# A change to a kernel

A Trainium2 kernel in raw Bass. Each change is traced through the code before it is run; then its result is given, and at the end why.

## The inputs

From the reference program:

~~~python
D_MODEL = 1024
BATCH = 1
SEQ = 256
DEPTH = 1
N_MOD = 6
EPS = 1e-6
GM_CHUNK = 128
GM_HEAD = 128
GM_GROUPS = D_MODEL // GM_HEAD
GM_WIDTH = GM_GROUPS * GM_HEAD
SSM_INNER = 2 * D_MODEL
SSM_HEAD_DIM = 64
SSM_HEADS = SSM_INNER // SSM_HEAD_DIM
SSM_GROUPS = 8
SSM_STATE = 128
SSM_CONV = 4
SSM_CHUNK = 128
CONV_DIM = SSM_INNER + 2 * SSM_GROUPS * SSM_STATE
D_FF = 4 * D_MODEL
IN_SIZES = (GM_WIDTH, GM_WIDTH, SSM_INNER, CONV_DIM, SSM_HEADS, D_MODEL, D_MODEL)
IN_WIDTH = sum(IN_SIZES)
DEPTH_2 = 2
N_MIXERS = 3
D_FF_2 = 2816
LN_EPS = 1e-5
DEEPNORM_ALPHA = (2 * DEPTH_2) ** 0.25
DEEPNORM_BETA = (8 * DEPTH_2) ** -0.25
A_HEADS = 8
A_HEAD_DIM = D_MODEL // A_HEADS
MOBA_BLOCK = 256
MOBA_TOPK = 3
MOBA_Q_CHUNK = 32
REL_BUCKETS = 32
REL_MAX_EXACT = REL_BUCKETS // 2
REL_MAX_DIST = 128
POOL_WINDOWS = (2, 4, 8, 16)
POOL_GROUP = D_MODEL // len(POOL_WINDOWS)
C_HEADS = 4
C_HEAD_DIM = D_MODEL // C_HEADS
C_CONV = 4
C_CHUNK = 64
_drawn_inputs = setup_inputs
def setup_inputs(seed=0):
    out = dict(first_inputs(seed))
    for name, value in second_inputs(seed + 1).items():
        if name != "x":
            out[name + "_2"] = value
    return out
def setup_inputs(seed=0):
    import zlib
    import numpy as np
    out = dict(_drawn_inputs(seed))
    spreads = {}
    factors = {'b_mod': 3.4,
     'gm_norm_w': 22.004,
     'gm_bs': 4.761,
     'conv_b': 8.0,
     'd_skip': 6.682,
     'ssm_norm_w': 6.571,
     'rel_bias_2': 4.799}
    for name, (base, spread) in spreads.items():
        noise = np.random.default_rng([zlib.crc32(name.encode()), seed]).standard_normal(out[name].shape)
        drawn = base * np.exp(spread * noise) if base else spread * noise
        out[name] = jnp.asarray(drawn.astype(out[name].dtype))
    for name, factor in factors.items():
        out[name] = (out[name] * factor).astype(out[name].dtype)
    return out
~~~

## The kernel

This version passes the check below. Parts that the changes do not touch are left out, as marked.

~~~python
import concourse.bass as bass
from concourse import mybir
from contextlib import ExitStack
F32 = mybir.dt.float32
F32R = mybir.dt.float32r
ACT = mybir.ActivationFunctionType
ALU = mybir.AluOpType
AX = mybir.AxisListType
P = 128
T = 256
TT = T // P
D = 1024
KD = D // P
CHUNK = 512
PANEL = 4 * CHUNK
BANKS = 4
# ... lines 17 to 31 left out
POOL_BLOCKS = (2, 3, 0, 1)
# ... lines 33 to 63 left out
STAGES = (
# ... lines 65 to 71 left out
INDEX = {s[0]: n for n, s in enumerate(STAGES)}
NORMED = ("out", "ff2", "down0", "att_out", "down1", "down2", "pool_out", "down3")
SUMMED_AHEAD = tuple(n for n in NORMED if n not in ("out", "att_out", "pool_out"))
WIDE = ("ff1", "gu0", "gu1", "gu2", "gu3")
LONG = ("ff2", "down0", "down1", "down2", "down3")
# ... lines 77 to 84 left out
def panels_of(stage):
    name, kb, groups, kind = stage
    return len(DENSE) if kind == "plan" else kb * groups // 4
def before(sem, stage):
    mixed = 4 if sem == "operand" else 0
# ... lines 90 to 97 left out
    for stage, g, p in DENSE[KD:]:
# ... lines 99 to 110 left out
def taken_count(stage, g, h):
    return 2 * GROUP_ORDER[stage].index(g) + h + 1
# ... lines 113 to 128 left out
def two_blocks(nc, panels, x_in, c_in, cols_in, heads_in, ws_in, bs_in, wdt_in, rel_in, onehot_in, inv_in,
               skew, cum_rows, out):
    ctx = ExitStack()
    with ctx:
# ... lines 133 to 138 left out
        XS = sb("XS", [P, KD, 2, T])
        st = sb("st", [P, 4, T])
# ... lines 141 to 228 left out
        banks = ctx.enter_context(nc.psum_tensor("banks", [P, 2 * BANKS, CHUNK], F32))
# ... lines 230 to 234 left out
        panel_hi, panel_lo, half_used = sem("panel_hi"), sem("panel_lo"), sem("half_used")
# ... lines 236 to 239 left out
        bank_done, bank_x = sem("bank_done"), sem("bank_x")
        act_step = sem("act_step")
        vec_step = sem("vec_step")
        S = {n: sem(n) for n in (
            "params_loaded c_loaded late_loaded consts_ready c_spread late_panel c_kept c_silu c_rowed c_moved scales_raised "
            "v_folded x_folded x_log rel_hi rel_split v_log mod_used mod_taken ws_loaded dt_got silu_done mix_sum "
            "norm_whole norm_squares stat_log mean_sum x_early squares stat_sums stat_var stat_root stat_mean norm_part norm_centred norm_y norm_hi norm_lo norm_x "
            "ident_r_ready "
            "sgu_vn sgu_vt sgu_vcopy sgu_mix sgu_y sgu_hi sgu_lo ws_masked "
            "wdt_hi wdt_lo dt_raw dt_y dt_exp dt_one dt_ln dt_ea dt_a bs_clear bs_rounded bs_split y_log cum_done cum_got cum_copied cum_stored decay_gaps "
            "cb_done cb_copied xt_done xdt_done exp_done causal_clear causal_set m_done y_done y_skip "
            "y_gated y_sq y_added y_sums y_var y_root y_f y_hi y_lo "
            "rest_kept x_first rel_loaded rel_masked rev_done rev_copied rev_other rev_stored near_loaded "
            "conv_first conv_tap tiny_set v_copied s_done s_biased s_max p_exp p_norm "
            "pt_done pt_copied o_done o_hi o_lo "
            "pool_hi pool_lo pool_f pads_clear pool_block pool_kept pool_y_hi pool_y_lo inv_loaded x_stored").split()}
        block = ctx.enter_context(nc.Block())
        xb = XS[:, :, 0, :]
        sq = XS[:, :, 1, :]
        c_late = xbc[:, 16:20, :].rearrange("p b t -> p (b t)")
        causal = part[:, :, :].rearrange("p a t -> p (a t)")[:, 0:3 * P]
        ev8 = ev[:, :, :, :].rearrange("p a b t -> p (a b) t")
        def decay(n):
# ... lines 263 to 268 left out
        def stat_bank(stage):
            if stage in ("x", "v"):
                return {"x": 4, "v": 7}[stage]
            return BANKS * ((FIRST_GROUP[INDEX[stage] + 1] - 1) % 2)
        att_group = FIRST_GROUP[INDEX["att_out"]] % 2
# ... lines 274 to 280 left out
        def att_half(i):
            return FIRST_PANEL[INDEX["vals"]] + i // 2, i % 2
        POOLED = FIRST_PANEL[INDEX["pool_group"]]
        def pool_bank(n, b):
            return BANKS * ((FIRST_GROUP[INDEX["pool_group"]] + n) % 2) + b
# ... lines 286 to 301 left out
        def by_bank(s, g):
            return STAGES[s][0] in NORMED and isinstance(g, int) and g == STAGES[s][2] - 1
        def bank_count(s, b):
            return (BANKS - 1) * NORMED.index(STAGES[s][0]) + b + 1
# ... lines 306 to 316 left out
        def raw_place(q):
            whole = PLAN.index(DENSE[q]) if q < len(DENSE) else q + MODS
            return whole % RAW, q % SPLIT, whole // RAW
        def through(s, g):
            kb = STAGES[s][1]
            if STAGES[s][0] == "att_out":
                return FIRST_PANEL[s] + 3 + g
            return FIRST_PANEL[s] + (2 * g + 2 if kb == 8 else -(-kb * (g + 1) // 4))
        def run(eng, s, split, take_up):
            kb, n, kind = STAGES[s][1:4]
            if kb == 8:
                def body(g, u, turn):
                    split(*ahead(s, g, u, turn, 0))
                    last = kind in URGENT and isinstance(g, int) and g == n - 1
                    if last and STAGES[s][0] in NORMED:
                        take_up(s, g, (FIRST_GROUP[s] + u) % 2)
                    elif last:
# ... lines 334 to 341 left out
            for q in range(FIRST_PANEL[s], FIRST_PANEL[s + 1]):
                a = q + SPLIT
                last = q == FIRST_PANEL[s + 1] - 1
                alone = last and STAGES[s][0] in NORMED
                if a < PANELS and not alone:
                    split(a, a % RAW, a % SPLIT, raw_turn(a), halves=(0,) if last else (0, 1))
                for g in range(n):
                    if through(s, g) == q + 1:
# ... lines 350 to 352 left out
        def split_after(split, stage_name, half):
            q = FIRST_PANEL[INDEX[stage_name] + 1] - 1 + SPLIT
# ... lines 355 to 357 left out
        def _(sp):
            sp.dma_start(c_one[:, :], c_in).then_inc(S["c_loaded"], 16)
            sp.dma_start(rel[0:32, :], rel_in).then_inc(S["rel_loaded"], 16)
            sp.dma_start(onehot[:, :], onehot_in).then_inc(S["rel_loaded"], 16)
            for b in range(0, KD, 2):
                sp.dma_start(xb[:, b:b + 2, :], x_in[:, b:b + 2, :]).then_inc(x_landed[b // 2], 16)
            for r in range(RAW):
                sp.dma_start(raw[:, r, :], panels[r]).then_inc(loaded[r], 16)
                if r == 0:
                    sp.dma_start(cols[:, :], cols_in).then_inc(S["params_loaded"], 16)
            for q in range(RAW, len(PLAN) + RAW):
                name, g, p = PLAN[q - RAW]
                if name == "mod":
                    sp.wait_ge(S["mod_used"], g + 1)
                else:
                    sp.wait_ge(panel_lo, 2 * (AT[name, g, p] + 1))
                sp.dma_start(raw[:, q % RAW, :], panels[q]).then_inc(loaded[q % RAW], 16)
            def refill(n, r):
                sp.wait_ge(panel_lo, 2 * (RAW * n + r - RAW - MODS + 1))
                sp.dma_start(raw[:, r, :], panels[RAW * n + r]).then_inc(loaded[r], 16)
            whole = PANELS + MODS
            with sp.Fori(len(PLAN) // RAW + 1, whole // RAW) as n:
                for r in range(RAW):
                    refill(n, r)
            for q in range(whole // RAW * RAW, whole):
                refill(q // RAW, q % RAW)
            for g in range(4):
                sp.wait_ge(S["norm_x"], KD * 5 + 2 * (g + 1))
                two = slice(2 * g, 2 * g + 2)
                sp.dma_start(out[:, two, :], xb[:, two, :]).then_inc(S["x_stored"], 16)
            sp.wait_ge(S["x_stored"], 64)
        @block.gpsimd
        def _(pool):
            pool.memset(ident[:, :], 0.0).then_inc(S["consts_ready"], 1)
            pool.memset(ones[:, :], 1.0).then_inc(S["consts_ready"], 1)
            pool.memset(mean_w[:, :], 1.0 / D).then_inc(S["consts_ready"], 1)
            pool.memset(gmean_w[:, :], 1.0 / T).then_inc(S["consts_ready"], 1)
            pool.memset(tri[:, :], 1.0).then_inc(S["consts_ready"], 1)
            pool.wait_ge(S["consts_ready"], 5)
            pool.affine_select(out=ident[:, :], in_=ident[:, :], compare_op=ALU.not_equal, fill=1.0,
# ... lines 398 to 404 left out
            pool.wait_ge(half_used, 2 * KD - 2)
# ... lines 406 to 423 left out
            pool.tensor_tensor(bs_r[32:33, :], bs[32:33, :], bs_r[32:33, :], ALU.subtract).then_inc(S["bs_split"], 1)
# ... lines 425 to 436 left out
            def y_lo(g):
                two = slice(2 * g, 2 * g + 2)
                pool.wait_ge(S["y_hi"], g + 1)
                pool.tensor_tensor(YB[:, two, 1, :], xbc[:, two, :], YB[:, two, 0, :], ALU.subtract)\
# ... lines 441 to 475 left out
            pool.wait_ge(half_used, 2 * FIRST_PANEL[INDEX["out"]])
# ... lines 477 to 480 left out
            def add_first_group(n):
                k = n - 2
                done = BANKS * SUMMED_AHEAD.index(NORMED[k])
                pool.wait_ge(taken, FIRST_GROUP[INDEX[NORMED[k]]] + 1)
# ... lines 485 to 496 left out
            pool.wait_ge(half_used, 2 * FIRST_PANEL[INDEX["ff1"]])
# ... lines 498 to 502 left out
            for i in range(6):
                if NORMED[i + 2] in SUMMED_AHEAD:
                    add_first_group(4 + i)
                if NORMED[i + 2] == "down2":
                    pool.wait_ge(half_used, 2 * FIRST_PANEL[INDEX["pool_in"]])
                    pool.memset(pu[:, :, 0:PAD], 0.0).then_inc(S["pads_clear"], 1)
                    pool.memset(pw[:, :, 0:PAD], 0.0).then_inc(S["pads_clear"], 1)
                if i < 5:
                    pool.wait_ge(S["norm_lo"], KD * (4 + i))
                for m in range(KD if i < 5 else 0):
                    at = COLS["ln_b"] + KD * i + m
                    pool.tensor_scalar(xb[:, m, :], xb[:, m, :], cols[:, at:at + 1], None, ALU.add)\
                        .then_inc(S["norm_x"], 1)
        @block.tensor
        def _(pe):
            def products(group_u, q, panel_slot, operand, k, starts, stops, chunks=range(4), ready=None, rounded=None, each=None,
                         blocks=range(BANKS), wide=False):
                def wide_product(b, c):
                    bank, at, kk = banks[:, BANKS * group_u + b, :], c * CHUNK + b * P, k + c - chunks[0]
                    pe.matmul(bank, w_hi[:, panel_slot, at:at + P], operand[:, kk, :, :].rearrange("p a t -> p (a t)"),
                              start=starts and c == chunks[0], stop=False)
                    return pe.matmul(bank[:, 0:T], w_lo[:, panel_slot, at:at + P], operand[:, kk, 0, :], start=False,
                                     stop=stops and c == chunks[-1])
                def product(b, c):
                    if wide:
# ... lines 528 to 530 left out
                    kk = k + c - chunks[0]
                    if ready is not None and b == 0:
                        ready(kk + 1)
                    pe.matmul(acc, w_lo[:, panel_slot, at:at + P], operand[:, kk, 0, :],
                              start=starts and c == chunks[0], stop=False)
                    pe.matmul(acc, w_hi[:, panel_slot, at:at + P], operand[:, kk, 1, :], start=False, stop=False)
                    return pe.matmul(acc, w_hi[:, panel_slot, at:at + P], operand[:, kk, 0, :],
                                     start=False, stop=stops and c == chunks[-1])
                def whole_block(c):
                    kk = k + c - chunks[0]
                    accs = [(banks[:, BANKS * group_u + b, 0:T], c * CHUNK + b * P) for b in range(BANKS)]
                    rests = [banks[:, BANKS * group_u + b, T:2 * T] if wide else acc for b, (acc, at) in enumerate(accs)]
                    rounded(kk + 1)
                    for acc, at in accs:
                        pe.matmul(acc, w_lo[:, panel_slot, at:at + P], operand[:, kk, 0, :],
                                  start=starts and c == chunks[0], stop=False)
                        pe.matmul(acc, w_hi[:, panel_slot, at:at + P], operand[:, kk, 0, :], start=False, stop=False)
                    ready(kk + 1)
                    for rest, (acc, at) in zip(rests, accs):
                        last = pe.matmul(rest, w_hi[:, panel_slot, at:at + P], operand[:, kk, 1, :], start=False,
                                         stop=stops and c == chunks[-1])
                    return last
                if each is not None:
                    pe.wait_ge(panel_lo, 2 * q + 1)
                    for b in blocks:
                        for c in range(4):
# ... lines 557 to 559 left out
                            if b == blocks[-1] and c % 2:
                                last.then_inc(half_used, 1)
                            elif c == 3:
                                last.then_inc(each, 1)
                    return
                for half in range(2):
                    mine = [c for c in chunks if c // 2 == half]
# ... lines 567 to 577 left out
                    if mine:
                        last.then_inc(half_used, 1)
            def psum_free(s, g):
                need(pe, taken, FIRST_GROUP[s] + g - 1)
            def stage_k8(name, operand, ready=None, rounded=None):
                s = INDEX[name]
                def body(g, u, turn):
                    for p in range(2):
# ... lines 586 to 588 left out
                        if name == "pool_in" and g == 1 and p == 1:
                            products((FIRST_GROUP[s] + u) % 2, FIRST_PANEL[s] + 3, split_slot(s, u, p), operand, 4, False, True,
                                     each=S["pool_block"], blocks=POOL_BLOCKS)
                            continue
                        products((FIRST_GROUP[s] + u) % 2, FIRST_PANEL[s] + 2 * g + p, split_slot(s, u, p), operand, 4 * p,
                                 p == 0, p == 1, ready=ready if first else None, rounded=rounded if first else None,
                                 each=bank_done if p and by_bank(s, g) else None, wide=name in WIDE)
# ... lines 596 to 609 left out
            def operand_of(name, blocks):
                return lambda k: pe.wait_ge(operand_lo, before("operand", INDEX[name]) + -(-k // blocks))
            def stage_long(name, operand, kb, ready):
                s = INDEX[name]
                for q in range(panels_of(STAGES[s])):
                    parts = {}
                    for c in range(4):
                        parts.setdefault((4 * q + c) // kb, []).append(c)
                    for g, chunks in parts.items():
                        k = 4 * q + chunks[0] - g * kb
                        if k == 0:
                            psum_free(s, g)
                        if g == 0:
                            ready(k + len(chunks))
                        products((FIRST_GROUP[s] + g) % 2, FIRST_PANEL[s] + q, (FIRST_PANEL[s] + q) % SPLIT, operand, k,
                                 k == 0, k + len(chunks) == kb, chunks=chunks,
                                 each=bank_done if k + len(chunks) == kb and by_bank(s, g) else None, wide=g == 0)
            def plan_half(q, half, operand, ready=None):
                stage, g, p = DENSE[q]
                panels = 4 if stage == "branch_ssm" else 2
                pe.wait_ge(panel_lo, 2 * q + half + 1)
                for h, bank in enumerate(PLAN_BANKS[stage, g]):
                    if p == 0 and half == 0 and BANK_BEFORE[stage, g, h] is not None:
                        before_it = BANK_BEFORE[stage, g, h]
                        pe.wait_ge(half_taken[before_it[0]], taken_count(*before_it))
                    for b in (2 * h, 2 * h + 1):
                        acc = banks[:, bank, b % 2 * T:b % 2 * T + T]
                        for c in (2 * half, 2 * half + 1):
# ... lines 638 to 641 left out
                            pe.matmul(acc, w_lo[:, q % SPLIT, at:at + P], operand[:, k, 0, :],
                                      start=p == 0 and c == 0 and b % 2 == 0, stop=False)
                            pe.matmul(acc, w_hi[:, q % SPLIT, at:at + P], operand[:, k, 1, :], start=False, stop=False)
                            last = pe.matmul(acc, w_hi[:, q % SPLIT, at:at + P], operand[:, k, 0, :], start=False,
# ... lines 646 to 648 left out
                last.then_inc(half_used, 1)
            def front_half(k, half):
# ... lines 651 to 661 left out
                last.then_inc(half_used, 1)
            def stats(n, mean, stage=None):
                b = stat_bank(stage)
                if stage in NORMED:
                    k = NORMED.index(stage)
# ... lines 667 to 672 left out
                    if mean:
                        if not late:
                            whole(mean_at, 0, True)
                        pe.matmul(mean_at, mean_w[:, :], xb[:, KD - 2, :], start=late, stop=False)
                        pe.wait_ge(taken, FIRST_GROUP[INDEX[stage] + 1])
                        last = pe.matmul(mean_at, mean_w[:, :], xb[:, KD - 1, :], start=False, stop=not late)
                        if not late:
                            last.then_inc(S["mean_sum"], 1)
                    if not late:
                        pe.wait_ge(S["norm_squares"], k + 1 - (k > NORMED.index("att_out")))
# ... lines 683 to 701 left out
            def busy_border(stage):
                k, bank = NORMED.index(stage) + 1, stat_bank(stage) + 3
# ... lines 704 to 889 left out
            def value_half(g, p, half):
                q = FIRST_PANEL[INDEX["vals"]] + 2 * g + p
                pe.wait_ge(panel_lo, 2 * q + half + 1)
                if p == 0 and half == 0:
                    pe.wait_ge(taken, FIRST_GROUP[INDEX["att_out"]] - 1 + g)
                for t in range(TT):
                    to, tokens = banks[:, value_bank(g, t), :], slice(t * P, t * P + P)
                    for c in (2 * half, 2 * half + 1):
                        k, w = 4 * p + c, slice(c * CHUNK, c * CHUNK + CHUNK)
# ... lines 899 to 901 left out
                last.then_inc(half_used, 1)
            def out_half(g, p, half):
                q = FIRST_PANEL[INDEX["att_out"]] + 2 * p + g
# ... lines 905 to 916 left out
                last.then_inc(half_used, 1)
            def att_scores(h):
                if h == 0:
                    pe.wait_ge(taken, FIRST_GROUP[INDEX["att_out"]])
                if h >= 2:
                    pe.wait_ge(S["s_max"], h - 1)
                to = banks[:, score_bank(h), :]
                pe.matmul(to[:, 0:P], qk[:, h, 0:P], qk[:, 8 + h, 0:P], start=True, stop=True)
                pe.matmul(to[:, P:3 * P], qk[:, h, P:T], qk[:, 8 + h, :], start=True, stop=True)\
                    .then_inc(S["s_done"], 1)
            def att_transpose(h):
                pe.wait_ge(S["p_norm"], h + 1)
# ... lines 929 to 933 left out
            def att_values(h):
                pe.wait_ge(S["v_copied"], 2 if h < 4 else 4)
# ... lines 936 to 955 left out
            q = FIRST_PANEL[INDEX["att_out"]] + 3
            products(1 - att_group, q, q % SPLIT, AO, 4, False, True, each=bank_done)
# ... lines 958 to 963 left out
            s = INDEX["pool_group"]
            for n in range(2):
# ... lines 966 to 980 left out
                last.then_inc(half_used, 1)
# ... lines 982 to 993 left out
        def _(act):
            def split(q, r, sl, turn, behind=None, halves=(0, 1)):
                for half in halves:
                    if half == 0:
                        act.wait_ge(loaded[r], 16 * turn + 16)
                    need(act, half_used, 2 * (q - SPLIT if behind is None else behind) + half + 1)
                    w = slice(half * PANEL // 2, (half + 1) * PANEL // 2)
                    act.activation(w_hi[:, sl, w], raw[:, r, w], ACT.Copy).then_inc(panel_hi, 1)
            def square(s, g, b):
# ... lines 1003 to 1006 left out
                act.activation(sq[:, BANKS * g + b, :], xb[:, BANKS * g + b, :], ACT.Square).then_inc(S["squares"], 1)
            def group_banks(G):
                return banks[:, BANKS * G:BANKS * G + BANKS, 0:T]
            def products_done(s, g):
                act.wait_ge(half_used, 2 * through(s, g))
            def stage(name, post):
                run(act, INDEX[name], split, post)
            def nothing(s, g, G):
                pass
            def keep_rest(s, g, G, to):
                products_done(s, g)
                act.activation(to, banks[:, BANKS * G:BANKS * G + BANKS, T:2 * T], ACT.Copy).then_inc(S["rest_kept"], 1)
            def round_into(dest, blocks=BANKS):
                view = dest[:, :, 0, :].rearrange("p (g b) t -> p g b t", b=blocks)
                def post(s, g, G):
                    act.wait_ge(multiplied, before("multiplied", s) + g + 1)
                    act.activation(view[:, g, :, :], ev[:, G, 0:blocks, :], ACT.Copy).then_inc(operand_hi, 1)
                return post
            def glu_post(s, g, G):
                need(act, operand_lo, before("operand", s) + g - 1)
# ... lines 1027 to 1030 left out
            def relu2_post(s, g, G):
                need(act, operand_lo, before("operand", s) + g - 1)
                keep_rest(s, g, G, ev[:, G, :, :])
                round_into(HH)(s, g, G)
            def squares_post(s, g, G):
                if by_bank(s, g):
# ... lines 1037 to 1043 left out
                act.activation(by_group(sq)[:, g, :, :], by_group(xb)[:, g, :, :], ACT.Square)\
                    .then_inc(S["squares"], BANKS)
            act.wait_ge(S["tiny_set"], 2)
            def load_table(func):
                act.activation(tiny[:, 1:2], tiny[:, 0:1], func).then_inc(act_step, 1)
            def root(n):
                load_table(ACT.Sqrt)
                act.wait_ge(S["stat_var"], n + 1)
                act.activation(st[:, 1, :], st[:, 1, :], ACT.Sqrt).then_inc(S["stat_root"], 1)
            def border_root(n, mean, stage_name):
                if mean:
                    act.wait_ge(S["mean_sum"], n - 3)
                    act.activation(st[:, 3, :], banks[:, stat_bank(stage_name), 0:T], ACT.Square).then_inc(S["stat_mean"], 1)
                if stage_name not in SUMMED_AHEAD:
                    split_after(split, stage_name, 0)
                if mean:
                    act.wait_ge(S["stat_var"], n + 1)
                    act.activation(st[:, 1, :], st[:, 1, :], ACT.Ln).then_inc(S["stat_log"], 1)
                    act.wait_ge(S["stat_log"], n - 3)
                else:
                    act.wait_ge(S["stat_sums"], n + 1)
                    act.activation(st[:, 1, :], banks[:, stat_bank(stage_name) + 1, 0:T], ACT.Ln, bias=tiny[:, 2:3])\
                        .then_inc(S["stat_var"], 1)
                    act.wait_ge(S["stat_var"], n + 1)
                act.activation(st[:, 2, :], st[:, 1, :], ACT.Exp, scale=-0.5).then_inc(S["stat_root"], 1)
            def norm_rounded(k, src, bias, stage_name):
                for m in range(KD):
                    act.wait_ge(S["norm_y"], KD * k + m + 1)
                    if bias is None:
                        ins = act.activation(H[:, m, 0, :], src[:, m, :], ACT.Copy)
# ... lines 1074 to 1076 left out
                    if m == 3:
                        split_after(split, stage_name, 1)
            def rev_copy(h):
                act.wait_ge(S["rev_done"], h + 1)
                act.activation(rev[:, h, :], banks[:, REV_BANK[h], :], ACT.Copy).then_inc(S["rev_copied"], 1)
            def x_square(b):
                act.wait_ge(x_landed[b // 2], 16)
                act.activation(sq[:, b:b + 2, :], xb[:, b:b + 2, :], ACT.Square).then_inc(S["squares"], 2)
# ... lines 1085 to 1095 left out
            act.activation(st[:, 1, :], st[:, 1, :], ACT.Ln).then_inc(S["x_log"], 1)
            act.wait_ge(S["x_log"], 1)
            act.activation(st[:, 2, :], st[:, 1, :], ACT.Exp, scale=-0.5).then_inc(S["stat_root"], 1)
# ... lines 1099 to 1117 left out
            act.activation(ident_r[:, :], ident[:, :], ACT.Copy).then_inc(S["ident_r_ready"], 1)
            act.wait_ge(S["late_loaded"], 32)
            act.activation(wdt_r[:, :, 0, :], wdt[:, :, :], ACT.Copy).then_inc(S["wdt_hi"], 1)
            def bank_ready(stage, g, h):
                if stage in ("v", "u"):
                    act.wait_ge(half_used, 2 * KD - (stage == "v"))
                elif h == 0:
                    act.wait_ge(first_bank_done, DENSE_ORDER.index((stage, g)) + 1)
                else:
                    act.wait_ge(half_used, 2 * AT[stage, g, 1] + 2)
# ... lines 1128 to 1136 left out
            def first_taps(g, h):
                n = GROUP_ORDER["xbc"].index(g)
                need(act, S["silu_done"], n - 1)
                bank_ready("xbc", g, h)
                for b in (2 * h, 2 * h + 1):
                    m = BANKS * g + b
                    w, c0 = COLS["conv_w"] + CONV * m + CONV - 1, COLS["conv_b"] + m
                    act.activation(ev[:, n % 2, b, :], banks[:, PLAN_BANKS["xbc", g][h], b % 2 * T:b % 2 * T + T],
                                   ACT.Identity, bias=cols[:, c0:c0 + 1], scale=cols[:, w:w + 1])\
                        .then_inc(S["conv_first"], 1)
# ... lines 1147 to 1150 left out
            def copy_turned(j):
                act.wait_ge(S["sgu_vt"], j + 1)
                act.activation(v_nat[:, 2 * j:2 * j + 2, :, :].rearrange("p m t d -> p (m t d)"),
                               banks[:, 5 + j % 3, :], ACT.Copy).then_inc(S["sgu_vcopy"], 1)
            def sgu_rounded(j):
                act.wait_ge(S["sgu_y"], j + 1)
                act.activation(YA[:, 2 * j:2 * j + 2, 0, :], u_t[:, 2 * j:2 * j + 2, :], ACT.Copy).then_inc(S["sgu_hi"], 1)
            def logs_and_roots():
# ... lines 1159 to 1163 left out
                act.activation(st[:, 1, :], st[:, 1, :], ACT.Ln).then_inc(S["v_log"], 1)
                act.wait_ge(S["v_log"], 1)
                act.activation(st[:, 2, :], st[:, 1, :], ACT.Exp, scale=-0.5).then_inc(S["stat_root"], 1)
# ... lines 1167 to 1178 left out
            for q in range(KD - SPLIT, FILL):
# ... lines 1180 to 1187 left out
                if n == 15:
                    act.wait_ge(S["cum_done"], 1)
                    act.activation(cum_row[:, :], banks[0:32, 6, 0:3 * P], ACT.Copy).then_inc(S["cum_copied"], 1)
# ... lines 1191 to 1212 left out
                if ends and name == "xbc":
                    owed = GROUP_ORDER["xbc"].index(g)
# ... lines 1215 to 1236 left out
            def y_roots(first, count):
# ... lines 1238 to 1241 left out
                act.activation(st[:, at:at + count, :], st[:, at:at + count, :], ACT.Ln).then_inc(S["y_log"], count)
# ... lines 1243 to 1245 left out
            def y_hi(g):
                act.wait_ge(S["y_f"], 2 * (g + 1))
                act.activation(YB[:, 2 * g:2 * g + 2, 0, :], xbc[:, 2 * g:2 * g + 2, :], ACT.Copy).then_inc(S["y_hi"], 1)
# ... lines 1249 to 1298 left out
            def layer_norm(stage_name, last=False):
# ... lines 1300 to 1303 left out
                else:
                    for m in range(KD):
                        act.wait_ge(S["norm_y"], KD * norms[0] + m + 1)
                        act.activation(xb[:, m, :], xb[:, m, :], ACT.Identity, bias=cols[:, at + m:at + m + 1])\
                            .then_inc(S["norm_x"], 1)
# ... lines 1309 to 1316 left out
            def exps(h):
                act.wait_ge(S["s_max"], h + 1)
                pr = probs[:, h % 4, :]
                act.activation(pr[:, 0:P], pr[:, 0:P], ACT.Exp, bias=sm[:, h, 2:3], accum_out=sm[:, h, 4:5])\
                    .then_inc(S["p_exp"], 1)
                act.activation(pr[:, P:3 * P], pr[:, P:3 * P], ACT.Exp, bias=sm[:, h, 3:4], accum_out=sm[:, h, 5:6])\
                    .then_inc(S["p_exp"], 1)
            def probs_turned(h):
# ... lines 1325 to 1327 left out
                act.activation(probs_t[:, h % 4, :], banks[:, NEAR + 2, 0:3 * P], ACT.Copy).then_inc(S["pt_copied"], 1)
            def head_rounded(h):
                act.wait_ge(S["o_done"], h + 1)
                act.activation(AO[:, h, 0, :], banks[:, head_bank(h), 0:T], ACT.Copy).then_inc(S["o_hi"], 1)
            for i in range(14):
# ... lines 1333 to 1336 left out
                if i in (3, 7):
                    for t in range(TT):
                        act.activation(v_tok[:, t, i // 4 * CHUNK:i // 4 * CHUNK + CHUNK], banks[:, value_bank(i // 4, t), :],
                                       ACT.Copy).then_inc(S["v_copied"], 1)
# ... lines 1341 to 1344 left out
            for b in range(BANKS):
                if b < BANKS - 1:
                    act.wait_ge(S["x_early"], b + 1)
                else:
                    act.wait_ge(taken, FIRST_GROUP[INDEX["att_out"]] + 1)
                act.activation(sq[:, b, :], xb[:, b, :], ACT.Square).then_inc(S["squares"], 1)
            squares_post(INDEX["att_out"], 1, 1 - att_group)
# ... lines 1352 to 1354 left out
            def split_ahead(p, halves=(0, 1)):
                q = FIRST_PANEL[INDEX["pool_in"]] + p
                split(q, *raw_place(q), halves=halves)
            def pool_kept():
                s = INDEX["pool_in"]
                products_done(s, 0)
                act.activation(pu[:, BANKS:KD, PAD:], group_banks(FIRST_GROUP[s] % 2), ACT.Copy).then_inc(taken, 1)
            def pool_pair_kept(w):
                s = INDEX["pool_in"]
# ... lines 1364 to 1368 left out
                act.activation(pu[:, 2 * w:2 * w + 2, PAD:], banks[:, bank:bank + 2, 0:T], ACT.Copy)\
                    .then_inc(S["pool_kept"] if w else taken, 1)
            def pool_rounded(n):
                b = (slice(BANKS, KD), slice(2, 4), slice(0, 2))[n]
                act.wait_ge(S["pool_f"], n + 1)
                act.activation(PG[:, b, 0, :], pooled[:, b, :], ACT.Copy).then_inc(S["pool_hi"], 1)
            def pool_scaled(n):
                act.wait_ge(half_used, 2 * POOLED + n + 1)
                for b in range(BANKS):
                    at = COLS["pool_scale"] + BANKS * (1 - n) + b
                    act.activation(H[:, BANKS * n + b, 0, :], banks[:, pool_bank(n, b), 0:T], ACT.Copy,
# ... lines 1380 to 1400 left out
        def _(vec):
# ... lines 1402 to 1409 left out
            def split(q, r, sl, turn, behind=None, halves=(0, 1)):
                for half in halves:
                    w = slice(half * PANEL // 2, (half + 1) * PANEL // 2)
                    vec.wait_ge(panel_hi, 2 * q + half + 1)
                    vec.tensor_tensor(w_lo[:, sl, w], raw[:, r, w], w_hi[:, sl, w], ALU.subtract).then_inc(panel_lo, 1)
            def split_half(q, half):
                split(q, *raw_place(q), halves=(half,))
            def products_done(s, g):
                vec.wait_ge(half_used, 2 * through(s, g))
            def group_banks(G):
                return banks[:, BANKS * G:BANKS * G + BANKS, 0:T]
            def bank_post(s, g, G, b, new_x):
# ... lines 1422 to 1424 left out
                else:
                    vec.wait_ge(bank_done, bank_count(s, b))
                new_x(BANKS * g + b, banks[:, BANKS * G + b, 0:T]).then_inc(taken if last else bank_x, 1)
            def stage(name, post):
                def take_up(s, g, G):
                    post(s, g, G)
                run(vec, INDEX[name], split, take_up)
# ... lines 1432 to 1441 left out
            def lo_into(dest, blocks=BANKS):
                view = dest.rearrange("p (g b) a t -> p g b a t", b=blocks)
                def post(s, g, G):
                    vec.wait_ge(operand_hi, before("operand", s) + g + 1)
                    vec.tensor_tensor(view[:, g, :, 1, :], ev[:, G, 0:blocks, :], view[:, g, :, 0, :], ALU.subtract)\
# ... lines 1447 to 1460 left out
            def deep_x(m, e):
                return vec.scalar_tensor_tensor(xb[:, m, :], xb[:, m, :], ALPHA, e, ALU.mult, ALU.add)
            def added_x(m, e):
                return vec.tensor_tensor(xb[:, m, :], xb[:, m, :], e, ALU.add)
            def gated_x(col):
                def new_x(m, e):
                    return vec.scalar_tensor_tensor(xb[:, m, :], e, mod[:, col + m:col + m + 1], xb[:, m, :],
                                                    ALU.mult, ALU.add)
                return new_x
            def add_block(name, m):
                k = NORMED.index(name)
# ... lines 1472 to 1474 left out
                ins = vec.tensor_tensor(part[:, :, :], XS[:, 0, :, :] if m == 1 else part[:, :, :], XS[:, m, :, :], ALU.add)
                if m == 5:
                    ins.then_inc(S["norm_whole"], 1)
                else:
                    step(ins)
            def add_square(name):
                k = NORMED.index(name)
                vec.wait_ge(S["norm_whole"], k + 1)
                vec.wait_ge(S["squares"], KD * (k + 2) + KD - 1)
                vec.tensor_tensor(part[:, 1, :], part[:, 1, :], sq[:, KD - 2, :], ALU.add).then_inc(S["norm_squares"], 1)
            def last_group(name, g, G, new_x):
                alone = name in SUMMED_AHEAD
                adds = {3: (5,)} if alone else {1: (1, 2), 2: (3,), 3: (4,), 4: (5,)} if name == "att_out" else {2: (4,), 3: (5,)}
                for b in range(BANKS + 1):
                    if b == BANKS - 1 and alone:
                        vec.wait_ge(S["norm_part"], BANKS * SUMMED_AHEAD.index(name) + BANKS)
                    for m in adds.get(b, ()):
                        add_block(name, m)
                    if b == BANKS - 1 and name != "att_out":
                        add_square(name)
                    if b < BANKS:
                        bank_post(INDEX[name], g, G, b, new_x)
            def split_but_last(name):
                def split_some(q, *place, halves=(0, 1)):
                    split(q, *place, halves=(0,) if q == FIRST_PANEL[INDEX[name] + 1] else halves)
                return split_some
            def stage_x(name, new_x, biased=0, more_x=None, own_split=None):
                def take_up(s, g, G):
                    if biased:
                        vec.wait_ge(S["norm_x"], KD * biased)
                    if by_bank(s, g):
                        last_group(name, g, G, new_x)
                        if name in SUMMED_AHEAD:
                            split_after(split, name, 0)
                        else:
                            split_half(FIRST_PANEL[s + 1], 1)
                        return
                    products_done(s, g)
                    if name in LONG:
                        for b in range(BANKS):
                            new_x(BANKS * g + b, banks[:, BANKS * G + b, 0:T]).then_inc(S["x_first"], 1)
                        for b in range(BANKS):
                            vec.wait_ge(S["x_first"], BANKS * LONG.index(name) + b + 1)
                            last = more_x(BANKS * g + b, banks[:, BANKS * G + b, T:2 * T])
                    else:
                        for b in range(BANKS):
                            last = new_x(BANKS * g + b, banks[:, BANKS * G + b, 0:T])
                    last.then_inc(taken, 1)
                    if name not in SUMMED_AHEAD:
                        for m in (1, 2, 3):
                            add_block(name, m)
                run(vec, INDEX[name], own_split or (split if name in SUMMED_AHEAD else split_but_last(name)), take_up)
            def centred(stage, m):
                vec.tensor_tensor(xb[:, m, :], xb[:, m, :], banks[:, stat_bank(stage), 0:T], ALU.subtract)\
                    .then_inc(S["norm_centred"], 1)
            def variance(n, mean, eps, stage=None):
                if mean:
                    vec.wait_ge(S["stat_mean"], n - 3)
                    centred(stage, 0)
                    centred(stage, 1)
                vec.wait_ge(S["stat_sums"], n + 1)
                b = stat_bank(stage)
                if mean:
                    step(vec.scalar_tensor_tensor(st[:, 1, :], banks[:, b + 1, 0:T], eps, st[:, 3, :], ALU.add, ALU.subtract))
                    vec.tensor_scalar(st[:, 1, :], st[:, 1, :], eps, None, ALU.max).then_inc(S["stat_var"], 1)
                else:
                    vec.tensor_scalar(st[:, 1, :], banks[:, b, T:2 * T], eps, None, ALU.add).then_inc(S["stat_var"], 1)
            def inverse_root(n):
                vec.wait_ge(S["stat_root"], n + 1)
                step(vec.reciprocal(st[:, 2, :], st[:, 1, :]))
            def apply_norm(k, dest, scale, bias, stage_name, mean=False, operand=True):
                def scaled(m):
                    if mean:
                        vec.wait_ge(S["norm_centred"], KD * (k - 3) + m + 1)
                    vec.scalar_tensor_tensor(dest[:, m, :], xb[:, m, :], scale[:, m:m + 1], st[:, 2, :], ALU.mult,
                                             ALU.mult).then_inc(S["norm_y"], 1)
                def lo(m):
                    vec.wait_ge(S["norm_hi"], KD * k + m + 1)
                    if bias is None:
                        ins = vec.tensor_tensor(H[:, m, 1, :], dest[:, m, :], H[:, m, 0, :], ALU.subtract)
                    else:
                        ins = vec.scalar_tensor_tensor(H[:, m, 1, :], dest[:, m, :], bias[:, m:m + 1], H[:, m, 0, :],
                                                       ALU.add, ALU.subtract)
                    ins.then_inc(S["norm_lo"], 1)
                if mean:
                    centred(stage_name, 2)
                    centred(stage_name, 3)
                vec.wait_ge(S["stat_root"], k + 2)
                for m in range(KD + 1):
                    if m == 5 or m == 3 and stage_name not in SUMMED_AHEAD:
                        split_after(split, stage_name, m // 2 - 1)
                    if m < KD:
                        scaled(m)
                    if mean and m + 4 < KD:
                        centred(stage_name, m + 4)
                    if m == 0 and operand:
                        lo(0)
                    if m > 1 and operand:
                        lo(m - 1)
            def mod_panel(n, between=None):
                pair = (KD + n, n) if n < KD else (2 * n, 2 * n + 1)
                if n < MODS_IN_GATES:
                    q = PLAN.index(("mod", n, 0))
                    vec.wait_ge(loaded[q % RAW], 16 * (q // RAW) + 16)
# ... lines 1579 to 1592 left out
                both = slice(n, KD + n + 1, KD) if n < KD else slice(2 * n, 2 * n + 2)
                vec.tensor_tensor(mod[:, both], mod[:, both], cols[:, at:at + 48][:, both], ALU.add).then_inc(S["mod_taken"], 1)
            def x_scaled(m):
                vec.scalar_tensor_tensor(ev8[:, m, :], xb[:, m, :], mod[:, KD + m:KD + m + 1], st[:, 2, :], ALU.mult,
                                         ALU.mult).then_inc(S["norm_y"], 1)
            def x_rest(b):
                vec.wait_ge(S["norm_hi"], b + 1)
                vec.scalar_tensor_tensor(H[:, b, 1, :], ev8[:, b, :], mod[:, b:b + 1], H[:, b, 0, :], ALU.add,
                                         ALU.subtract).then_inc(S["norm_lo"], 1)
            vec.memset(tiny[:, 0:2], 1.0).then_inc(S["tiny_set"], 1)
            vec.memset(tiny[:, 2:3], EPS).then_inc(S["tiny_set"], 1)
# ... lines 1604 to 1608 left out
            vec.tensor_tensor(rel_r[:, 1, :], rel[:, :], rel_r[:, 0, :], ALU.subtract).then_inc(S["rel_split"], 1)
# ... lines 1610 to 1636 left out
            vec.tensor_tensor(wdt_r[:, :, 1, :], wdt[:, :, :], wdt_r[:, :, 0, :], ALU.subtract).then_inc(S["wdt_lo"], 1)
# ... lines 1638 to 1660 left out
            def v_normed():
                vec.wait_ge(S["stat_root"], 2)
                for m in range(KD):
                    at = COLS["gm_norm"] + m
                    vec.scalar_tensor_tensor(v_t[:, m, :], v_t[:, m, :], cols[:, at:at + 1], st[:, 2, :], ALU.mult,
                                             ALU.mult).then_inc(S["sgu_vn"], 1)
            def sgu_gated(j):
                two = slice(2 * j, 2 * j + 2)
                vec.wait_ge(S["sgu_mix"], j + 1)
                mixed = banks[:, (6, 7, 5, 6)[j], :].rearrange("p (m t) -> p m t", m=2)
                vec.tensor_tensor(u_t[:, two, :], mixed, u_t[:, two, :], ALU.mult).then_inc(S["sgu_y"], 1)
            def sgu_rest(j):
                two = slice(2 * j, 2 * j + 2)
                vec.wait_ge(S["sgu_hi"], j + 1)
                vec.tensor_tensor(YA[:, two, 1, :], u_t[:, two, :], YA[:, two, 0, :], ALU.subtract).then_inc(S["sgu_lo"], 1)
            def other_taps(g, h):
                n = GROUP_ORDER["xbc"].index(g)
                bank = PLAN_BANKS["xbc", g][h]
                for tap in range(CONV - 2, -1, -1):
                    back = CONV - 1 - tap
                    if back == 1:
                        vec.wait_ge(S["conv_first"], BANKS * n + 2 * h + 2)
                    else:
                        vec.wait_ge(S["conv_tap"], 2 * (CONV - 2) * n + (CONV - 2) * h + back - 1)
# ... lines 1685 to 1688 left out
                    last.then_inc(S["conv_tap"] if tap else half_taken["xbc"], 1)
            def mod_behind(q):
                behind = PLAN.index(DENSE[q]) + 1
# ... lines 1692 to 1725 left out
            def decayed_scores(n):
                vec.wait_ge(S["exp_done"], n + 1)
                vec.wait_ge(S["cb_copied"], n // 2 + 1)
                two = decay(n).rearrange("p (r i) -> p r i", r=2)
# ... lines 1730 to 1750 left out
            def y_variance(g):
# ... lines 1752 to 1754 left out
                vec.tensor_scalar(st[:, g % 4, :], banks[:, 3, 0:T], EPS, None, ALU.add).then_inc(S["y_var"], 1)
# ... lines 1756 to 1763 left out
            def bank_ready(stage, g, h, panels):
                if h == 0:
                    vec.wait_ge(first_bank_done, DENSE_ORDER.index((stage, g)) + 1)
                else:
                    vec.wait_ge(half_used, 2 * AT[stage, g, panels - 1] + 2)
            def gate_times(g, h):
                two = slice(BANKS * g + 2 * h, BANKS * g + 2 * h + 2)
# ... lines 1771 to 1774 left out
            def mixed(g, h):
                two = slice(BANKS * g + 2 * h, BANKS * g + 2 * h + 2)
# ... lines 1777 to 1781 left out
                vec.tensor_tensor(ev8[:, two, :], ev8[:, two, :], gate_a[:, two, :], ALU.add).then_inc(S["mix_sum"], 1)
            def mixed_rest(g, h):
                two = slice(BANKS * g + 2 * h, BANKS * g + 2 * h + 2)
# ... lines 1785 to 1861 left out
            def biased_scores(h):
                vec.wait_ge(S["s_done"], h + 1)
# ... lines 1864 to 1866 left out
                vec.scalar_tensor_tensor(pr[:, 0:P], b[:, 0:P], SCALE, near[:, h, P:T], ALU.mult, ALU.add)\
                    .then_inc(S["s_biased"], 1)
                vec.scalar_tensor_tensor(pr[:, P:3 * P], b[:, P:3 * P], SCALE, near[:, h, :], ALU.mult, ALU.add)\
                    .then_inc(S["s_biased"], 1)
                vec.wait_ge(S["s_biased"], 2 * h + 1)
                step(vec.reduce_max(sm[:, h, 0:1], pr[:, 0:P], AX.X))
                vec.wait_ge(S["s_biased"], 2 * h + 2)
                step(vec.reduce_max(sm[:, h, 1:2], pr[:, P:3 * P], AX.X))
                vec.tensor_scalar(sm[:, h, 2:4], sm[:, h, 0:2], -1.0, None, ALU.mult).then_inc(S["s_max"], 1)
            def normed_probs(h):
                vec.wait_ge(S["p_exp"], 2 * (h + 1))
# ... lines 1878 to 1880 left out
                vec.tensor_scalar(pr[:, P:3 * P], pr[:, P:3 * P], sm[:, h, 7:8], None, ALU.mult).then_inc(S["p_norm"], 1)
# ... lines 1882 to 1894 left out
            vec.wait_ge(S["norm_x"], KD * (norms[0] - 3))
            vec.wait_ge(half_used, 2 * through(INDEX["att_out"], 0))
# ... lines 1897 to 1927 left out
            def pool_rest(n):
                b = (slice(BANKS, KD), slice(2, 4), slice(0, 2))[n]
                vec.wait_ge(S["pool_hi"], n + 1)
                vec.tensor_tensor(PG[:, b, 1, :], pooled[:, b, :], PG[:, b, 0, :], ALU.subtract).then_inc(S["pool_lo"], 1)
# ... lines 1932 to 1940 left out
            vec.wait_ge(taken, FIRST_GROUP[INDEX["pool_in"]] + 1)
# ... lines 1942 to 1955 left out
            vec.wait_ge(taken, FIRST_GROUP[INDEX["pool_in"]] + 2)
# ... lines 1957 to 1968 left out
def kernel(**inputs):
# ... lines 1970 to 1973 left out
    def chunks(w):
# ... lines 1975 to 2043 left out
~~~

## The check

Each version is built for the chip and then run in the instruction-level simulator with its race detector on. The run must end, and the outputs must be finite and agree with the reference within bounds. A version can fail by a data race, a semaphore race, a deadlock, NaN or inf, wrong values, a read of memory that it has not written, or a refusal by the build. The simulator fills memory that was never written with NaN and refuses most reads of bytes that still belong to an earlier tile. The race detector takes semaphore waits and drains, with what follows from them, as order. Queue order serves between TensorE's matmuls and transposes, except in the row-tile case below; on another engine it does not order a compute instruction's write after an earlier compute instruction's read, whatever the distance. It also counts as data races, when nothing orders them, two engines on one PSUM bank and 32-partition quadrant, reads included; two matmuls from different row tiles of one tiling mode into one bank and quadrant; and two Pool instructions in which different Q7 cores both read or both write the same 16 partitions, the cores being counted from each operand's start partition. A wait on an engine's compute instruction covers its earlier compute instructions. Most reads of SBUF or PSUM bytes last written under another tensor's name are refused, padding included.

## Change 1, to the kernel above

~~~diff
--- before.py
+++ after.py
@@ -623,7 +623,8 @@
                             ready(k + len(chunks))
                         products((FIRST_GROUP[s] + g) % 2, FIRST_PANEL[s] + q, (FIRST_PANEL[s] + q) % SPLIT, operand, k,
                                  k == 0, k + len(chunks) == kb, chunks=chunks,
-                                 each=bank_done if k + len(chunks) == kb and by_bank(s, g) else None, wide=g == 0)
+                                 each=bank_done if k + len(chunks) == kb and by_bank(s, g) else None,
+                                 wide=g == 0 or k + len(chunks) < kb)
             def plan_half(q, half, operand, ready=None):
                 stage, g, p = DENSE[q]
                 panels = 4 if stage == "branch_ssm" else 2
@@ -1482,6 +1483,10 @@
                 vec.wait_ge(S["norm_whole"], k + 1)
                 vec.wait_ge(S["squares"], KD * (k + 2) + KD - 1)
                 vec.tensor_tensor(part[:, 1, :], part[:, 1, :], sq[:, KD - 2, :], ALU.add).then_inc(S["norm_squares"], 1)
+            def rests_added(name, g, G, new_x):
+                vec.wait_ge(half_used, 2 * (through(INDEX[name], g) - 1))
+                for b in range(BANKS):
+                    new_x(BANKS * g + b, banks[:, BANKS * G + b, T:2 * T]).then_inc(S["x_first"], 1)
             def last_group(name, g, G, new_x):
                 alone = name in SUMMED_AHEAD
                 adds = {3: (5,)} if alone else {1: (1, 2), 2: (3,), 3: (4,), 4: (5,)} if name == "att_out" else {2: (4,), 3: (5,)}
@@ -1493,7 +1498,11 @@
                     if b == BANKS - 1 and name != "att_out":
                         add_square(name)
                     if b < BANKS:
+                        if name in LONG:
+                            vec.wait_ge(S["x_first"], x_first_count(name, g, b))
                         bank_post(INDEX[name], g, G, b, new_x)
+            def x_first_count(name, g, b):
+                return KD * LONG.index(name) + BANKS * g + b + 1
             def split_but_last(name):
                 def split_some(q, *place, halves=(0, 1)):
                     split(q, *place, halves=(0,) if q == FIRST_PANEL[INDEX[name] + 1] else halves)
@@ -1503,7 +1512,9 @@
                     if biased:
                         vec.wait_ge(S["norm_x"], KD * biased)
                     if by_bank(s, g):
-                        last_group(name, g, G, new_x)
+                        if name in LONG:
+                            rests_added(name, g, G, new_x)
+                        last_group(name, g, G, more_x or new_x)
                         if name in SUMMED_AHEAD:
                             split_after(split, name, 0)
                         else:
@@ -1514,7 +1525,7 @@
                         for b in range(BANKS):
                             new_x(BANKS * g + b, banks[:, BANKS * G + b, 0:T]).then_inc(S["x_first"], 1)
                         for b in range(BANKS):
-                            vec.wait_ge(S["x_first"], BANKS * LONG.index(name) + b + 1)
+                            vec.wait_ge(S["x_first"], x_first_count(name, g, b))
                             last = more_x(BANKS * g + b, banks[:, BANKS * G + b, T:2 * T])
                     else:
                         for b in range(BANKS):
~~~

### Trace

1. Hunks in order.
- Hunk 1, `stage_long` on TensorE: `wide` becomes `g == 0 or k + len(chunks) < kb`. The last group of a LONG stage now writes columns `T:2 * T` of its four banks in every panel but its final one.
- Hunk 2: new `rests_added` on VectorE. It waits on `half_used`, reads `banks[:, BANKS * G + b, T:2 * T]`, updates `xb`, increments `x_first`.
- Hunk 3: a wait on `x_first` before each `bank_post`; new `x_first_count` with stride `KD` = 8 per stage.
- Hunk 4: `rests_added` is called before `last_group`, which now gets `more_x or new_x`.
- Hunk 5: group 0's `x_first` wait uses the new count.

2. Shape of the LONG stages. The `STAGES` lines are left out. The output is D = 1024, 8 blocks, 4 banks a group, so two groups. `ff2` contracts 4096, kb = 32; `down*` contract 2816, kb = 22. `panels_of` gives 32·2/4 = 16 and 22·2/4 = 11. With F = `FIRST_PANEL[s]`, `through(s, 1)` is F+16 and F+11. `through(s, 0)` is F+8 and F+ceil(22/4) = F+6.

3. TensorE by hand, group 1.
- kb = 32: q = 8 has k = 0, q = 14 has k = 24, k+4 = 28 < 32, wide. q = 15 has k = 28, k+4 = 32, not wide, `each=bank_done`.
- kb = 22: q = 5 splits into chunks [0,1] for group 0 (k = 20) and [2,3] for group 1 (k = 0, wide, starts). q = 6 has k = 2, q = 9 has k = 14, ending at 18, wide. q = 10 has k = 18, ending at 22, not wide, `each=bank_done`.

Are the written-bits right? `wide_product` opens with a whole-bank matmul, 2·T = 512 fp32 columns, `start=starts and c == chunks[0]`. It clears and writes the full bank, so both halves are defined. The final panel has `starts` false and adds three products into `0:T`. The sum of both halves is hi·hi + lo·hi + hi·lo over all k. No `stop=True` matmul ends on `T:2 * T`; the Trainium skill (PSUM — Partial Sum Buffer) states that the last flag has no effect and that a synchronised read in mid-group is allowed. The arithmetic holds.

4. `half_used` counts. Each panel gives two increments: `if mine: last.then_inc(half_used, 1)` per half. For q = 5, kb = 22, group 0 gives half 0 and group 1 half 1, two in all. In the `each` branch the increments fall at `b == blocks[-1] and c % 2`, that is bank 3, c = 1 and c = 3. Banks 0 to 2 increment `bank_done` at c = 3.

`rests_added` waits for `2 * (through - 1)`: 2(F+15) for `ff2`, 2(F+10) for `down*`. That value is reached when the last wide panel, q = 14 or q = 9, completes. The read of `T:2 * T` is therefore ordered after every write of those columns. The data is final.

5. What does TensorE do after that increment? It enters the final panel's `each` branch, whose printed wait is `pe.wait_ge(panel_lo, 2 * q + 1)`, and writes `0:T` of bank `BANKS * G + 0`, then +1, +2, +3, all 128 partitions. VectorE reads `T:2 * T` of the same four banks. The same skill page states that disjoint columns of one bank and quadrant still collide, and the check counts two engines on one bank and quadrant as a race. The question is whether either side is ordered against the other.

6. Is VectorE's read after TensorE's final panel? The waits ahead of it are `norm_x` (if `biased`), `half_used` ≥ 2(through−1), and those of earlier splits and take-ups. In `run`, at q = F+n−1 `alone` is true, since every LONG stage is in `NORMED`, so the split of `q + SPLIT` is skipped before the take-up. The last split VectorE made was at q−1, for a = F+n−2+SPLIT (in `down3`, where that a is not below `PANELS`, it was at q−2). It waits on `panel_hi`, which ScalarE gives after `half_used` ≥ 2(a−SPLIT)+half+1 = 2(F+n−2)+2 = 2(F+n−1). That is the same point as step 4 and no later. `bank_done` is waited on only in `bank_post`, after all four reads. Nothing places the reads after the final panel's matmuls.

7. Is TensorE's final panel after VectorE's read? `panel_lo` ≥ 2q+1 is met by the split of panel q itself, which VectorE issued `SPLIT` trips earlier, before `rests_added`. Lines 557 to 559 of the `each` branch are left out. They are unchanged, and any wait in them is likely on a count met before the take-up: one met by a VectorE instruction behind `last_group` would have deadlocked against `bank_done` in the passing version. The diff adds no TensorE wait on `x_first`. `ready` is called only `if g == 0`, `psum_free` only at `k == 0`. So the final panel's writes and the four reads in `rests_added` share banks with no order either way. This is a PSUM bank conflict, first met at `ff2`: VectorE reads bank `4G` columns 256:512 while panel 15 accumulates into columns 0:256. The lack of order holds on every schedule.

8. `x_first` counts. Per stage, group 0 increments four times and `rests_added` four times, 8 = `KD`. For `ff2`, index 0: group 0 waits 1..4, group 1 waits 5..8. For `down0`: 9..12 and 13..16. For `down3`, index 4: 33..36 and 37..40. All increments come from VectorE in the order counted, and each wait follows its increment in the queue. No deadlock and no ambiguous wait arises here.

9. `xb` ordering and values. `rests_added` applies `new_x` to `xb[:, 4+b]`: for `deep_x`, ALPHA·x + rest. `bank_post` then applies `more_x`, which group 0 already uses for its second addend, to `0:T`. The `x_first` wait orders that read after the write on the same engine. The calls that pass `more_x` are left out; group 0 calls it unguarded, so it is set for LONG stages. For `gated_x`, both passes add e·gate, which is linear. `norm_x` is waited on before `rests_added`, ahead of the first touch of `xb`. ScalarE's squares follow `bank_x` and `taken`, still incremented in `bank_post`. Values would be right.

10. Statistic banks. `stat_bank(stage)` is `BANKS * ((FIRST_GROUP[next] - 1) % 2)`, the last group's own banks, so `stats` overwrites bank b+1, and bank b where `mean` is set. Its first waits are left out; the printed one on `norm_squares` follows `add_square`, which comes after the rests and banks 0 to 2. The rests precede every `bank_post`, so any wait that covered the old reads covers them. Operands: one PSUM input, fp32, on VectorE, legal. No space is added.

11. Weighing. Counts close, values are consistent, and the build has nothing new to refuse. One fault remains: the reads of `T:2 * T` in `rests_added` are unordered against the final panel's matmuls into `0:T` of the same banks. The race detector should report it as a PSUM bank conflict at `ff2`, before any output is compared. The forecast is a data race.

Verdict before the run: it fails with a data race (chance of passing: 4 in 100).

### Result

The version failed with a data race.

~~~text
PsumBankConflict: PSUM bank conflict (core 0): DVE READ(banks) and the earlier PE WRITE(banks) both use PSUM bank 4, partitions 0-31, and nothing orders them: the earlier instruction is PE instruction #3977 and engine DVE is only synchronized with PE instructions through #3965.
Prior Instruction I-4740 :  PE Matmult out=[dt.float32@banks_set+2048:[[4096, 128], [1, 256]]] in=[dt.float32r@HH_set+15872:[[16384, 128], [1, 256]], dt.float32r@w_hi_set+3584:[[4096, 128], [1, 128]]] start_tensor_calc=False stop_tensor_calc=True tile_size=(128, 128) tile_position=(0, 0)  update:S[bank_done]++1
Current Instruction I-12384 : DVE TensorScalarPtr wait:S[half_used]>=174 out=[dt.float32@XS_set+2048:[[4096, 128], [1, 256]]] in=[dt.float32@banks_set+2304:[[4096, 128], [1, 256]], dt.float32@mod_set+44:[[48, 128], [1, 1]], dt.float32@XS_set+2048:[[4096, 128], [1, 256]]] op0=AluOpType.mult reverse0=False op1=AluOpType.add reverse1=False apply_transpose=False is_tensor_scalar_addr=False is_scalar_tensor_tensor=True is_tensor_tensor_scan=False negate_second_output=False  update:S[x_first]++1
~~~

## Trying a fix

Step 7 found it. DVE's `x_first` read at `banks_set+2304` is bank 4, columns `T:2 * T`; its `half_used` 174 ends at PE #3965. PE #3977 ends bank 4's twelve final-panel matmuls and increments `bank_done`. Those writes need a wait, bank by bank, on `x_first`.

~~~diff
--- before.py
+++ after.py
@@ -517,5 +517,5 @@
         def _(pe):
             def products(group_u, q, panel_slot, operand, k, starts, stops, chunks=range(4), ready=None, rounded=None, each=None,
-                         blocks=range(BANKS), wide=False):
+                         blocks=range(BANKS), wide=False, rests=None):
                 def wide_product(b, c):
                     bank, at, kk = banks[:, BANKS * group_u + b, :], c * CHUNK + b * P, k + c - chunks[0]
@@ -554,4 +554,6 @@
                     pe.wait_ge(panel_lo, 2 * q + 1)
                     for b in blocks:
+                        if rests is not None:
+                            pe.wait_ge(S["x_first"], rests + b + 1)
                         for c in range(4):
                             if b == blocks[0] and c == 2:
@@ -625,5 +627,6 @@
                                  k == 0, k + len(chunks) == kb, chunks=chunks,
                                  each=bank_done if k + len(chunks) == kb and by_bank(s, g) else None,
-                                 wide=g == 0 or k + len(chunks) < kb)
+                                 wide=g == 0 or k + len(chunks) < kb,
+                                 rests=KD * LONG.index(name) + BANKS * g)
             def plan_half(q, half, operand, ready=None):
                 stage, g, p = DENSE[q]
~~~

Each bank's final products now follow VectorE's read of its rest, while `half_used` keeps that read behind the wide writes. Counts are 5 to 8 for `ff2` and 37 to 40 for `down3`. No cycle appears: `rests_added` needs only the preceding panel and splits already made. The main risks are a left-out line in the `each` branch and the simulator's view of a read in mid-accumulation. Both look small, so a pass is likely. Chance of passing: 86 in 100.

The patched version stopped with an error in the simulator.

~~~text
RuntimeError: Attempt to read from psum tensor banks but that data is in the middle of an accumulation group. 
~~~

### A second try, on top of the first

The `PsumBankConflict` of the first try no longer shows; its cause was right, but its patch fell short, since the simulator refuses a read in mid-accumulation. `wide_product` starts the group over the whole bank with `stop=False`; for `ff2`, panels 8 to 14 leave `stops` false, and only panel 15's last product, into `0:T`, has `stop` true. The wait on `x_first` put the rest's read between them, most likely the read now refused, though the message names no instruction. Group 0 already reads `T:2 * T` after a stop on `0:T`. A repair therefore has to read each rest after its bank's last product: `bank_done` for banks 0 to 2, `half_used` at `2 * through` for bank 3. TensorE's new waits must go, or both engines would wait for each other.

~~~diff
--- before.py
+++ after.py
@@ -517,5 +517,5 @@
         def _(pe):
             def products(group_u, q, panel_slot, operand, k, starts, stops, chunks=range(4), ready=None, rounded=None, each=None,
-                         blocks=range(BANKS), wide=False, rests=None):
+                         blocks=range(BANKS), wide=False):
                 def wide_product(b, c):
                     bank, at, kk = banks[:, BANKS * group_u + b, :], c * CHUNK + b * P, k + c - chunks[0]
@@ -554,6 +554,4 @@
                     pe.wait_ge(panel_lo, 2 * q + 1)
                     for b in blocks:
-                        if rests is not None:
-                            pe.wait_ge(S["x_first"], rests + b + 1)
                         for c in range(4):
                             if b == blocks[0] and c == 2:
@@ -627,6 +625,5 @@
                                  k == 0, k + len(chunks) == kb, chunks=chunks,
                                  each=bank_done if k + len(chunks) == kb and by_bank(s, g) else None,
-                                 wide=g == 0 or k + len(chunks) < kb,
-                                 rests=KD * LONG.index(name) + BANKS * g)
+                                 wide=g == 0 or k + len(chunks) < kb)
             def plan_half(q, half, operand, ready=None):
                 stage, g, p = DENSE[q]
@@ -1487,9 +1484,11 @@
                 vec.wait_ge(S["squares"], KD * (k + 2) + KD - 1)
                 vec.tensor_tensor(part[:, 1, :], part[:, 1, :], sq[:, KD - 2, :], ALU.add).then_inc(S["norm_squares"], 1)
-            def rests_added(name, g, G, new_x):
-                vec.wait_ge(half_used, 2 * (through(INDEX[name], g) - 1))
-                for b in range(BANKS):
-                    new_x(BANKS * g + b, banks[:, BANKS * G + b, T:2 * T]).then_inc(S["x_first"], 1)
-            def last_group(name, g, G, new_x):
+            def rest_added(name, g, G, b, new_x):
+                if b < BANKS - 1:
+                    vec.wait_ge(bank_done, bank_count(INDEX[name], b))
+                else:
+                    products_done(INDEX[name], g)
+                new_x(BANKS * g + b, banks[:, BANKS * G + b, T:2 * T]).then_inc(S["x_first"], 1)
+            def last_group(name, g, G, new_x, rest_x=None):
                 alone = name in SUMMED_AHEAD
                 adds = {3: (5,)} if alone else {1: (1, 2), 2: (3,), 3: (4,), 4: (5,)} if name == "att_out" else {2: (4,), 3: (5,)}
@@ -1503,4 +1502,5 @@
                     if b < BANKS:
                         if name in LONG:
+                            rest_added(name, g, G, b, rest_x)
                             vec.wait_ge(S["x_first"], x_first_count(name, g, b))
                         bank_post(INDEX[name], g, G, b, new_x)
@@ -1516,7 +1516,5 @@
                         vec.wait_ge(S["norm_x"], KD * biased)
                     if by_bank(s, g):
-                        if name in LONG:
-                            rests_added(name, g, G, new_x)
-                        last_group(name, g, G, more_x or new_x)
+                        last_group(name, g, G, more_x or new_x, new_x)
                         if name in SUMMED_AHEAD:
                             split_after(split, name, 0)
~~~

Each rest is read after its bank's accumulation has ended and just before `bank_post` reads the other columns, so later waits that cover that read cover both. The `x_first` totals stay eight a stage, and the wide products and the two-part addition remain. TensorE no longer waits for these reads, so no cycle arises. What remains is a left-out caller or a value bound; the default `rest_x=None` serves calls with four arguments. A pass is very likely. Chance of passing: 90 in 100.

The patched version passed the check.

The run confirms the bank-by-bank waits in `rest_added`, not run on a chip. The patch cures both refusals and keeps the wide products and the split addition; it gives up adding each rest before its own bank's last product in the final panel. The first try's "Those writes need a wait" is too strong: reading the rest after them orders the pair too, as this patch does. "A repair therefore has to" is also too strong: ending the group at the last wide panel was not tried. That `rest_x=None` serves other callers rests on left-out lines. No other printed place needs mending.

## Why change 1 failed

The first rule, from the message and the Trainium skill (PSUM — Partial Sum Buffer): two engines must be ordered per bank and quadrant, even on disjoint columns. The second comes from the simulator: it refuses a read of PSUM data whose accumulation group is still open, even with the read ordered by semaphores.

Before the change, group 0 read `T:2 * T` only after `products_done(s, g)`, a wait on the full `2 * through(s, g)`, and the last group was read through `bank_post`, bank by bank, once that bank's matmuls were complete. Both rules were met there.

A chip would be harmed where the accesses of the first fault overlap in time: the skill page reports `PSUM_COLLISION`, status 1004, and mostly wrong data for the colliding reader (not run). The second rule is the simulator's: the same page says that hardware allows a synchronised read of a partial sum in mid-group.

The trace in hindsight. Steps 5 to 7 decided the first fault: the reads in `rests_added` are ordered neither after nor before the final panel's matmuls into the same banks, first at `ff2`. Step 3 noted that the group stays open on `T:2 * T` and took the chip's permission for a mid-group read as enough; the first try's run shows that the simulator refuses one, so step 11's count of one fault was short.

Step 2 inferred kb = 32 and two groups with `STAGES` left out; the message agrees (`HH` row 16384 = 32·512, `XS` offset 2048 = block 4). Step 7 argued around left-out lines of the `each` branch; the message settles that nothing orders the pair. Steps 9 and 10 rested on left-out `more_x` calls, square waits and `stats` waits. The patched version passed with the same two-part addition, now beside `bank_post`, which bears out step 9's "Values would be right" and the counts of step 8 for that order. Reads before the final panel were never run to an output.

To carry over. When a change makes VectorE read a finished column range of a PSUM bank early, check whether TensorE still has matmuls into other columns of that bank after the semaphore value waited on. Where those matmuls and the read share a 32-partition quadrant, either the reader's wait must cover those writes, or TensorE must wait for the read before it makes them. Then check that the accumulation group is closed at the read: holding TensorE back orders the pair but does not close the group, and the simulator refuses a read of an open one.
